# A change to a kernel

A Trainium2 kernel in Tile. Each change is traced through the code before it is run; then its result is given, and at the end why.

## The inputs

From the reference program:

~~~python
D_MODEL = 1024
BATCH = 1
SEQ = 256
DEPTH = 4
DEC_BATCH = 8
DEC_SEQ = 4
PAST_LEN = 2048
PAGE_SIZE = 128
N_MIXERS = 3
N_RET = (DEPTH + 2) // 3
N_SSD = (DEPTH + 1) // 3
N_GDN = DEPTH // 3
RET_HEADS = 4
RET_DK = D_MODEL // RET_HEADS
RET_DV = 2 * RET_DK
RET_QK = RET_HEADS * RET_DK
RET_V = RET_HEADS * RET_DV
RET_IN = 2 * RET_QK + 2 * RET_V
ROPE_BASE = 10000.0
SSD_INNER = 2 * D_MODEL
SSD_HEADDIM = 64
SSD_HEADS = SSD_INNER // SSD_HEADDIM
SSD_GROUPS = 8
SSD_STATE = 128
SSD_CONV_DIM = SSD_INNER + 2 * SSD_GROUPS * SSD_STATE
SSD_IN = SSD_INNER + SSD_CONV_DIM + SSD_HEADS
SSD_NORM_GROUP = SSD_INNER // SSD_GROUPS
GDN_KH = 8
GDN_VH = 16
GDN_DK = 128
GDN_DV = 128
GDN_KD = GDN_KH * GDN_DK
GDN_V = GDN_VH * GDN_DV
GDN_CONV_DIM = 2 * GDN_KD + GDN_V
GDN_IN = GDN_CONV_DIM + GDN_V + 2 * GDN_VH
CONV_W = 4
D_FF = 4 * D_MODEL
CHUNK = 64
RMS_EPS = 1e-6
kernel_name = "hybrid_retention_ssd_gdn_decoder_step"
~~~

The reference program's inputs, by name, type and shape:

~~~text
x_prompt: float32 [1, 256, 1024]
x_sample: float32 [8, 4, 1024]
state_ret: float32 [2, 8, 4, 256, 512]
state_ssd: float32 [1, 8, 32, 64, 128]
state_ssd_conv: float32 [1, 8, 3, 4096]
state_gdn: float32 [1, 8, 16, 128, 128]
state_gdn_conv: float32 [1, 8, 3, 4096]
norm_mix: float32 [4, 1024]
norm_mlp: float32 [4, 1024]
norm_final: float32 [1024]
ret_w_in: float32 [2, 1024, 6144]
ret_w_out: float32 [2, 2048, 1024]
ssd_w_in: float32 [1, 1024, 6176]
ssd_conv_w: float32 [1, 4, 4096]
ssd_conv_b: float32 [1, 4096]
ssd_dt_bias: float32 [1, 32]
ssd_a_log: float32 [1, 32]
ssd_d: float32 [1, 32]
ssd_norm: float32 [1, 2048]
ssd_w_out: float32 [1, 2048, 1024]
gdn_w_in: float32 [1, 1024, 6176]
gdn_conv_w: float32 [1, 4, 4096]
gdn_dt_bias: float32 [1, 16]
gdn_a_log: float32 [1, 16]
gdn_norm: float32 [1, 128]
gdn_w_out: float32 [1, 2048, 1024]
mlp_w_up: float32 [4, 1024, 4096]
mlp_w_down: float32 [4, 4096, 1024]
~~~

## The kernel

This version passes the check below. Parts that the changes do not touch are left out, as marked.

~~~python
import itertools
import numpy as np
from contextlib import ExitStack, nullcontext
import concourse.bass as bass
import concourse.tile as tile
from concourse import mybir
F32 = mybir.dt.float32
F32R = mybir.dt.float32r
I32 = mybir.dt.int32
AF = mybir.ActivationFunctionType
ALU = mybir.AluOpType
PSUM = bass.MemoryType.PSUM
D = 1024
SEQ = 256
DB, DS = 8, 4
NS = DB * DS
T = SEQ + NS
# ... lines 18 to 29 left out
def make_consts():
    f = np.float32
    c = {}
    c["ident"] = np.eye(128, dtype=f)
    half = 128
    inv = (10000.0 ** (-np.arange(half, dtype=np.float64) / half)).astype(f)
    u = np.arange(NS)
    ut, ub = u // DB, u % DB
    pos = np.concatenate([np.arange(SEQ, dtype=f), (ut + PAST).astype(f)]).astype(f)
    ang = (inv[:, None] * pos[None, :]).astype(f).astype(np.float64)
    c["rope"] = np.stack([np.cos(ang), np.sin(ang)], axis=1).astype(f)
    lg = np.log1p(-np.exp2(-5.0 - np.arange(RET_H))).astype(f).astype(np.float64)
    t = np.arange(SEQ)
    dm = np.zeros((RET_H, 128, 416))
    for h in range(RET_H):
        full = np.where(t[None, :] >= t[:, None], np.exp(lg[h] * (t[None, :] - t[:, None])), 0.0) / 16.0
        dm[h, :, 0:256] = full[0:128, :]
        dm[h, :, 256:384] = full[128:, 128:]
        same = (ub[:, None] == ub[None, :]) & (ut[None, :] >= ut[:, None])
        dm[h, :, 384:416] = np.tile(np.where(same, np.exp(lg[h] * (ut[None, :] - ut[:, None])), 0.0) / 16.0, (4, 1))
    c["ret_dm"] = dm.astype(f)
    kw = np.zeros((128, RET_H, 4))
    for h in range(RET_H):
        kw[:, h, 0] = np.exp(lg[h] * (255 - np.arange(128))) / 16.0
        kw[:, h, 1] = np.exp(lg[h] * (127 - np.arange(128))) / 16.0
        kw[:, h, 2] = np.tile(np.exp(lg[h] * (3 - ut)) / 16.0, 4)
    kw[:, :, 3] = np.stack([np.tile(np.exp(lg[h] * (ut + 1)), 4) for h in range(RET_H)], axis=1)
    c["ret_kw"] = kw.astype(f)
    c["g4"] = [float(f(np.exp(lg[h] * 4))) for h in range(RET_H)]
    mb = np.zeros((128, DB))
# ... lines 60 to 62 left out
    mf = np.zeros((DB, NS))
    mf[ub, u] = 1.0
    c["maskf"] = np.broadcast_to(mf.astype(f), (128, DB, NS)).copy()
    sel = np.zeros((128, 2))
# ... lines 67 to 70 left out
    tt = np.arange(128)
# ... lines 72 to 74 left out
    c["ssd_tris"] = np.tile((sb & (ut[:, None] <= ut[None, :])).astype(f), (1, 4))
    c["ssd_trss"] = np.tile((sb & (ut[:, None] > ut[None, :])).astype(f), (1, 4))
    c["ssd_istk"] = np.tile(np.eye(32, dtype=f), (4, 1))
    gm = np.ones((128, 416), f)
    gm[:, 0:128] = gm[:, 160:288] = c["ssd_tri"]
    gm[:, 128:160] = np.tile(c["ssd_tris"][:, 0:32], (4, 1)) / 4.0
    c["ssd_mask"] = gm
    x = np.arange(128)
    c["gdn_gm"] = np.concatenate([x[:, None] <= x[None, :], x[None, :] < x[:, None]], axis=1).astype(f)
# ... lines 84 to 86 left out
    c["gdn_b32"] = sj.astype(f)
    c["gdn_t4i"] = (s4 & (jt[:, None] <= jt[None, :])).astype(f)
    c["gdn_t4s"] = (s4 & (jt[:, None] > jt[None, :])).astype(f)
    x0 = np.zeros((128, 16, 8), f)
    for k in range(8):
        x0[x, 8 * (x % 2) + k, k] = 1.0
    c["gdn_x0"] = x0
    x1 = x % 4 // 2
    y1 = x % 32 // 16
    c["gdn_h16"] = np.concatenate([np.stack([x1 == 0, x1 == 1, np.where(y1 == 0, -1.0, 0.0), 0 * x], axis=1),
                                   y1[:, None] == np.arange(32)[None, :] // 16], axis=1).astype(f)
    lms = [s4 & (jt[:, None] // (2 * n) == jt[None, :] // (2 * n)) & ((jt // n % 2)[:, None] == 1) & ((jt // n % 2)[None, :] == 0)
           for n in (1, 2)]
# ... lines 100 to 105 stand in the diff
            u1[32 * h + u, h % 2, 32 * blk + u] = 1.0
    c["gdn_u1"] = u1
    return c
def run(gen):
    for _ in gen:
        pass
class K:
    def __init__(self, ctx, tc, I, O, C, layers):
        self.tc, self.nc, self.I, self.O, self.C = tc, tc.nc, I, O, C
        self.layers = layers
# ... lines 116 to 127 left out
        def cload(name, shape=None, src=None):
            a = I[name] if src is None else src
            t = self.const.tile(list(a.shape) if shape is None else shape, F32, name="c_" + name)
            nc.sync.dma_start(t, a)
            return t
# ... lines 133 to 137 left out
        with tc.high_priority(1000):
            self.ident = cload("ident")
    def vec_load(self):
        nc, I = self.nc, self.I
        v = self.t128("vecs_tok")
# ... lines 143 to 148 left out
        ps = self.ps("pv")
        nc.tensor.transpose(ps[:, 0:128], v, self.ident)
# ... lines 151 to 156 left out
    def ps(self, name, tag="m"):
        return self.psm.tile([128, 512], F32, name=name, tag=tag, bufs=2 if tag == "s" else 3)
# ... lines 159 to 162 left out
    def dense(self, xh, xl, w, evac, pre=None):
# ... lines 164 to 167 left out
        for c0 in range(0, n, cw):
# ... lines 169 to 178 left out
            for s0 in range(0, cn, sw):
                sn = min(sw, cn - s0)
                hs, ls = [], []
                for kh in range(0, kt, kt // 2):
                    wh = self.wsp.tile([128, kt // 2, sn], F32R, name="wh", tag="wh")
                    wl = self.wsp.tile([128, kt // 2, sn], F32R, name="wl", tag="wl")
                    src = raw[:, kh:kh + kt // 2, s0:s0 + sn]
# ... lines 186 to 192 left out
                for o in range(0, sn, 128):
                    os = slice(o, min(o + 128, sn))
# ... lines 195 to 199 left out
                    po = ps[:os.stop - o]
                    for k in range(kt):
                        nc.tensor.matmul(po, lhsT=hs[k][:, os], rhs=xh[k], start=(k == 0), stop=False)
                        nc.tensor.matmul(po, lhsT=hs[k][:, os], rhs=xl[k], start=False, stop=False)
                        self.last_mm = nc.tensor.matmul(po, lhsT=ls[k][:, os], rhs=xh[k], start=False,
# ... lines 205 to 210 left out
        for wait in chain:
# ... lines 212 to 231 left out
    def rsqrt(self, ms, rows=slice(0, 128)):
# ... lines 233 to 237 left out
    def norm_apply(self, rb):
        nc, nx = self.nc, self.nx
        for k in range(KT):
# ... lines 241 to 245 left out
            nc.scalar.activation(h, t, AF.Copy, scale=g)
# ... lines 247 to 251 left out
    def norm_add(self, k):
# ... lines 253 to 256 left out
        if k == KT - 1:
            sq = self.tf288("sq")
            nc.scalar.activation(sq, x, AF.Square)
            nc.vector.tensor_tensor(out=acc, in0=acc, in1=sq, op=ALU.add)
        if nx["g0"] < 64:
            h = self.xp.tile([128, T], F32R, name=f"xh{k}", tag=f"xh{k}")
            l = self.xp.tile([128, T], F32R, name=f"xl{k}", tag=f"xl{k}")
            nc.scalar.activation(h, x, AF.Copy, scale=g)
# ... lines 265 to 267 left out
        else:
            h = self.xp.tile([128, T], F32, name=f"xg{k}", tag=f"xh{k}")
            l = None
            if k < KT - 1:
                nc.scalar.activation(h, x, AF.Copy, scale=g)
# ... lines 273 to 276 left out
        if k == 0:
            nx["acc"] = self.tmp.tile([128, T], F32, name="acc", tag="acc", bufs=2)
            nc.scalar.activation(nx["acc"], x, AF.Square)
        elif k < KT - 1:
            sq = self.tf288("sq")
            nc.scalar.activation(sq, x, AF.Square)
            nc.gpsimd.tensor_tensor(out=acc, in0=acc, in1=sq, op=ALU.add)
    def tok_rstd(self, acc, n, eps=EPS):
        nc = self.nc
        m = 3 * len(acc)
        ps = self.ps("ps_st", "s")
        for a, ap in enumerate(acc):
            for g, (lo, hi) in enumerate(TOK):
# ... lines 290 to 294 left out
    def bcast(self, r, c):
        nc = self.nc
        ps = self.ps("ps_bc", "s")
        for g, (lo, hi) in enumerate(((0, 128), (128, 256), (256, 288))):
            rhs = self.ident if g < 2 else self.ident[:, 96:128]
# ... lines 300 to 305 left out
        ps = self.bcast(r, 0)
# ... lines 307 to 315 left out
    def run(self):
        nc, tc, I, O = self.nc, self.tc, self.I, self.O
        self.x = [self.xp.tile([128, T], F32, name=f"x{k}", tag=f"x{k}") for k in range(KT)]
        self.late = {"x4": self.xp.tile([128, 4, 2, 128], F32, name="lkv", tag="lkv"),
# ... lines 320 to 323 left out
        with tc.tile_pool(name="inp", bufs=1) as ip:
# ... lines 325 to 327 left out
            with tc.high_priority(1000):
                v = self.t128("norm_tok")[:32]
                nc.sync.dma_start(v, I["norm_mix"].rearrange("l (k p) -> (l k) p", p=128))
                for h in range(4):
                    hs = slice(h * D // 4, (h + 1) * D // 4)
# ... lines 333 to 339 left out
                ps = self.ps("pv")
                nc.tensor.transpose(ps[:, 0:32], v, self.ident[:32, :32])
                nc.vector.tensor_copy(self.vec[:, 0:32], ps[:, 0:32])
            self.norm_start(self.layers[0][2] * 8)
            for k in range(KT):
                ps = self.ps("ps_x")
                ks = slice(k * 128, (k + 1) * 128)
                nc.tensor.transpose(ps[:, 0:128], xt[:, 0, ks], self.ident)
                nc.tensor.transpose(ps[:, 128:256], xt[:, 1, ks], self.ident)
                nc.tensor.transpose(ps[:, 256:288], xs[:, ks], self.ident[:NS, :NS])
# ... lines 350 to 367 left out
        with tc.tile_pool(name="fin", bufs=1) as fp:
# ... lines 369 to 371 left out
            for hlf in range(2):
                hs = slice(hlf * 512, (hlf + 1) * 512)
                for g, (lo, n) in enumerate(((0, 128), (128, 128), (256, 32))):
# ... lines 375 to 378 left out
                    for q in range(4):
                        nc.tensor.transpose(ps[:n, q * 128:(q + 1) * 128], self.nx["h"][4 * hlf + q][:, lo:lo + n],
                                            self.ident)
# ... lines 382 to 385 left out
                    else:
                        nc.scalar.activation(y[:n, g, hs], ps[:n, 0:512], AF.Copy, scale=sc[:n])
# ... lines 388 to 397 left out
        nc, I = self.nc, self.I
# ... lines 399 to 476 left out
        nc.scalar.activation(th, gh, AF.Tanh, scale=0.5)
# ... lines 478 to 480 left out
        nc, tc, I, O, C = self.nc, self.tc, self.I, self.O, self.C
# ... lines 482 to 496 left out
        rp = E(tc.tile_pool(name=f"ret{i}", bufs=1))
# ... lines 498 to 627 left out
                S = rp.tile([128, 2, 2, 512], F32, name="S", tag="S", bufs=2)
# ... lines 629 to 765 left out
    def t128(self, name):
        return self.tmp.tile([128, 128], F32, name=name, tag="t128", bufs=3)
# ... lines 768 to 773 left out
        V = nc.vector
        V.scalar_tensor_tensor(out=a, in0=x, scalar=-1.0, in1=x, op0=ALU.mult, op1=ALU.max)
        nc.scalar.activation(u, a, AF.Exp, scale=-1.0)
        V.tensor_scalar(out=a, in0=u, scalar1=2.0, scalar2=None, op0=ALU.add)
        V.reciprocal(a, a)
        V.tensor_tensor(out=s, in0=u, in1=a, op=ALU.mult)
        V.tensor_tensor(out=s2, in0=s, in1=s, op=ALU.mult)
        V.tensor_scalar(out=p, in0=s2, scalar1=1.0 / 17, scalar2=None, op0=ALU.mult)
        for k in (15, 13, 11, 9, 7, 5, 3):
            V.scalar_tensor_tensor(out=p, in0=p, scalar=1.0 / k, in1=s2, op0=ALU.add, op1=ALU.mult)
        V.scalar_tensor_tensor(out=p, in0=p, scalar=1.0, in1=s, op0=ALU.add, op1=ALU.mult)
        V.tensor_scalar(out=r, in0=x, scalar1=0.0, scalar2=None, op0=ALU.max)
        V.scalar_tensor_tensor(out=r, in0=p, scalar=2.0, in1=r, op0=ALU.mult, op1=ALU.add)
# ... lines 787 to 807 left out
        row = pool.tile([1, sum(a.shape[0] for a in srcs)], F32, name="rows")
# ... lines 809 to 815 left out
        ps = self.ps("ps_row")
        self.nc.tensor.matmul(ps[:, 0:n], lhsT=self.ones[0:1], rhs=row, start=True, stop=True)
        return ps
    def ssd(self, ctx, j, i):
        nc, tc, I, O, C = self.nc, self.tc, self.I, self.O, self.C
# ... lines 821 to 824 left out
        V, A, G, PE = nc.vector, nc.scalar, nc.gpsimd, nc.tensor
        def cload(name):
            a = I[name]
            t = cp.tile(list(a.shape), F32, name="c_" + name)
            nc.sync.dma_start(t, a)
            return t
        tri, trs, tris, trss, istk, gmask = (cload(n) for n in
# ... lines 832 to 834 left out
        row = self.rows_load(cp, [I["ssd_dt_bias"][j], I["ssd_a_log"][j], I["ssd_d"][j]])
# ... lines 836 to 841 left out
        ps = self.rows_bc(row)
        A.copy(dtb, ps[:, 0:32])
        A.activation(nea, ps[:, 32:64], AF.Exp)
        for r in range(2):
            rs = slice(64 * r, 64 * r + 64)
            V.tensor_copy(dsk[rs], ps[rs, 64:96].rearrange("p (q r) -> p r q", r=2)[:, r])
        V.tensor_scalar(out=nea, in0=nea, scalar1=-1.0, scalar2=None, op0=ALU.mult)
        V.tensor_scalar(out=bias, in0=self.vec[:, 72:104], scalar1=0.5, scalar2=None, op0=ALU.mult)
        cw, cb = yield from self.conv_setup(cp, I["ssd_conv_w"][j], I["state_ssd_conv"][j])
        yield
        rp = E(tc.tile_pool(name=f"ssd{i}", bufs=1))
# ... lines 853 to 860 left out
        def bcm(ap, n):
            return ap.unsqueeze(1).broadcast_to([ap.shape[0], n, ap.shape[1]])
        tok = self.gates_tok(rp, xh, xl, w[:, 6144:6176], wg, rb)
        V.tensor_tensor(out=tok, in0=tok, in1=bcm(dtb, 3), op=ALU.add)
# ... lines 865 to 868 left out
        for d in range(4):
            V.tensor_tensor(out=la[:, :, d], in0=dt, in1=bcm(nea, 3), op=ALU.mult)
        la2 = la.rearrange("p g d h -> p g (d h)")
        lab = rp.tile([32, 32, DB], F32, name="lab")
        V.tensor_tensor(out=lab, in0=bc3(la2[0:32, 2, 0:32], DB), in1=bcm(self.maskb[0:32], 32), op=ALU.mult)
        ps = self.ps("ps_ct")
        def mm(o, l, r, start=True, stop=True):
            PE.matmul(o, lhsT=l, rhs=r, start=start, stop=stop)
# ... lines 877 to 898 left out
        ps = self.ps("ps_cT")
# ... lines 900 to 905 left out
        V.scalar_tensor_tensor(out=cts, in0=cth, scalar=self.sel[:, 0:1], in1=ps[:, 0:T], op0=ALU.mult, op1=ALU.add)
# ... lines 907 to 916 left out
        def scan(m):
            u = units[m]
            xs, Bt, Ct = u["xs"], u["B"], u["C"]
            hs = slice(8 * m, 8 * m + 8)
# ... lines 921 to 923 left out
            for tt in range(2):
                ps = self.ps("ps_xt")
                for a in range(4):
                    PE.transpose(ps[:, a * 128:(a + 1) * 128], xs[a][:, tt * 128:(tt + 1) * 128], self.ident)
                V.tensor_tensor(out=xdt[:, tt].rearrange("p (h d) -> p h d", d=64),
                                in0=ps.rearrange("p (h d) -> p h d", d=64), in1=bc3(dt[:, tt, hs], 64), op=ALU.mult)
                G.tensor_tensor(out=xw[:, tt].rearrange("p (h d) -> p h d", d=64),
# ... lines 931 to 933 left out
            for a, src in enumerate(xs + Bt):
                V.tensor_copy(rep[:, a], src[:, SEQ:T].unsqueeze(1).broadcast_to([128, 4, NS]))
            rep2 = rep.rearrange("p a r t -> p a (r t)")
            ps = self.ps("ps_xs")
            for a in range(4):
                PE.transpose(ps[:, a * 128:(a + 1) * 128], rep2[:, a], self.ident)
# ... lines 940 to 945 left out
            G.tensor_tensor(out=xws.rearrange("p (h d) -> p h d", d=64), in0=xds.rearrange("p (h d) -> p h d", d=64),
# ... lines 947 to 951 left out
            for tt in range(2):
                for g in range(2):
                    PE.transpose(ps[:, tt * 256 + g * 128:tt * 256 + (g + 1) * 128], Bt[g][:, tt * 128:(tt + 1) * 128],
                                 self.ident)
            A.copy(btok.rearrange("p a b c -> p (a b c)"), ps)
            ps = self.ps("ps_bs")
            for g in range(2):
                PE.transpose(ps[:, g * 128:(g + 1) * 128], rep2[:, 4 + g], self.ident)
# ... lines 960 to 965 left out
            for g in range(2):
# ... lines 967 to 969 left out
                mm(ps[:, 128:160], rep2[:, 4 + g], Ct[g][:, SEQ:T])
                t = rp.tile([128, 416], F32, name="gm", tag=f"gm{g}")
                V.tensor_tensor(out=t, in0=ps[:, 0:416], in1=gmask, op=ALU.mult)
# ... lines 973 to 975 left out
            for g in range(2):
                cm = rp.tile([128, DB, NS], F32, name="cm", tag="cm")
                G.tensor_tensor(out=cm, in0=bcm(Ct[g][:, SEQ:T], DB), in1=self.maskf, op=ALU.mult)
                bm = rp.tile([128, DB, 128], F32R, name="bm", tag="bm")
                G.tensor_tensor(out=bm, in0=bcm(bst[:, g * 128:(g + 1) * 128], DB), in1=bc3(self.maskb, 128), op=ALU.mult)
                S = [rp.tile([128, DB, 128], F32, name="S", tag="S", bufs=3) for q in range(2)]
# ... lines 982 to 984 left out
                for bq in range(2):
                    sTs = []
                    for bp in (2 * bq, 2 * bq + 1):
                        ps = self.ps("ps_sT", "s")
                        for b in range(2):
                            for q in range(2):
                                PE.transpose(ps[:, (2 * b + q) * 128:(2 * b + q + 1) * 128], S[q][:, 2 * bp + b], self.ident)
# ... lines 992 to 998 left out
                for q in range(2):
                    for bh in range(2):
                        up = self.ps("ps_up")
                        mm(up, xwt[:, (2 * g + q) * 128:(2 * g + q + 1) * 128],
                           bm[:, 4 * bh:4 * bh + 4].rearrange("p b n -> p (b n)"))
                        if bh == 0:
                            for b in range(4):
                                A.activation(S[q][:, 4 * bh + b], S[q][:, 4 * bh + b], AF.Copy,
                                             scale=dec[:, 4 * m + 2 * g + q, 4 * bh + b:4 * bh + b + 1])
                            s4 = S[q][:, 4 * bh:4 * bh + 4].rearrange("p b n -> p (b n)")
                            V.tensor_tensor(out=s4, in0=s4, in1=up, op=ALU.add)
                        else:
                          for b in range(4):
                            V.scalar_tensor_tensor(out=S[q][:, 4 * bh + b], in0=S[q][:, 4 * bh + b],
                                                   scalar=dec[:, 4 * m + 2 * g + q, 4 * bh + b:4 * bh + b + 1],
# ... lines 1014 to 1020 left out
            def decays(pr):
                Ps = []
                for r in range(2):
                    h = 8 * m + 2 * pr + r
# ... lines 1025 to 1027 left out
                    for (o, n, src, gi) in ((160, 128, 0, 0), (0, 128, 128, 1), (128, 32, 256, 2)):
                        A.activation(Et[:, o:o + n], bc[:, src:src + n], AF.Relu, scale=-1.0, bias=ct[:, gi, h:h + 1])
                    A.activation(Et[:, 288:416], bc[:, 128:256], AF.Exp, bias=rc0[:, h:h + 1])
                    A.activation(Et[:, 0:288], Et[:, 0:288], AF.Exp, scale=-1.0)
                    V.tensor_tensor(out=Et, in0=Et, in1=gm[pr // 2], op=ALU.mult)
# ... lines 1033 to 1037 left out
            for pr in range(4):
                nxt = decays(pr + 1) if pr < 3 else None
# ... lines 1040 to 1042 left out
                hd = [(y[64 * r:64 * r + 64], slice(64 * (2 * pr + r), 64 * (2 * pr + r) + 64), P[r]) for r in range(2)]
# ... lines 1044 to 1051 left out
                t = rp.tile([128, T], F32, name="yv", tag=f"yv{pr}")
                V.scalar_tensor_tensor(out=t, in0=xs[pr], scalar=dsk[:, 4 * m + pr:4 * m + pr + 1], in1=y[:, 0:T],
# ... lines 1054 to 1058 left out
            for pr in range(4):
                for tt in range(2):
                    mm(ps[:, pr * 128:(pr + 1) * 128], xw[:, tt, pr * 128:(pr + 1) * 128], btok[:, tt, pr // 2],
# ... lines 1062 to 1073 left out
        def fin(m, ah, al):
            u = units.pop(m)
            acc = []
            for a in range(4):
                y = u["y"][a]
                G.tensor_tensor(out=y, in0=y, in1=u["sg"][a], op=ALU.mult)
                if a % 2 == 0:
                    acc.append(rp.tile([128, T], F32, name="gacc", tag=f"gacc{a}"))
                    A.activation(acc[-1], y, AF.Square)
                else:
                    sq = self.tf288("gsq")
                    A.activation(sq, y, AF.Square)
# ... lines 1086 to 1098 left out
        self.units(proj, scan, gate, fin, I["ssd_w_out"][j], i)
    def gdn(self, ctx, j, i):
        nc, tc, I, O, C = self.nc, self.tc, self.I, self.O, self.C
        E = ctx.enter_context
        cp = E(tc.tile_pool(name=f"gdnc{i}", bufs=1))
        yield
        w = I["gdn_w_in"][j]
        V, A, G, PE = nc.vector, nc.scalar, nc.gpsimd, nc.tensor
        ident = self.ident
        def cload(name):
            a = I[name]
# ... lines 1110 to 1116 stand in the diff
        e2 = cp.tile([128, 16], F32R, name="e2")
        row = self.rows_load(cp, [I["gdn_dt_bias"][j], I["gdn_a_log"][j]])
        dtb = cp.tile([128, 16], F32, name="dtb")
        nea = cp.tile([128, 16], F32, name="nea")
        wg = self.gates_load(cp, w[:, 6144:6176])
        yield
        A.mul(e2, istk[:, 0:16], 0.5)
        ps = self.rows_bc(row)
        A.copy(dtb, ps[:, 0:16])
        A.activation(nea, ps[:, 16:32], AF.Exp)
        V.tensor_scalar(out=nea, in0=nea, scalar1=-1.0, scalar2=None, op0=ALU.mult)
        cw, cb = yield from self.conv_setup(cp, I["gdn_conv_w"][j], I["state_gdn_conv"][j])
        yield
        rp = E(tc.tile_pool(name=f"gdn{i}", bufs=1))
# ... lines 1131 to 1133 left out
        for k, n in enumerate(("ssd_tri", "ssd_trs", "gdn_t4i", "gdn_t4s")):
# ... lines 1135 to 1142 left out
        def bcm(ap, n):
            return ap.unsqueeze(1).broadcast_to([ap.shape[0], n, ap.shape[1]])
        def mm(o, l, r, start=True, stop=True):
            PE.matmul(o, lhsT=l, rhs=r, start=start, stop=stop)
# ... lines 1147 to 1150 left out
        ax = self.t128("ax")[:, 0:48].rearrange("p (g h) -> p g h", g=3)
        A.activation(beta, tok[:, :, 0:16], AF.Tanh, scale=0.5)
        V.tensor_scalar(out=beta, in0=beta, scalar1=0.5, scalar2=0.5, op0=ALU.mult, op1=ALU.add)
        V.tensor_tensor(out=ax, in0=tok[:, :, 16:32], in1=bcm(dtb, 3), op=ALU.add)
        sp = self.softplus(rp, ax.rearrange("p g h -> p (g h)"), 48)
        V.tensor_tensor(out=g, in0=sp.rearrange("p (g h) -> p g h", g=3), in1=bcm(nea, 3), op=ALU.mult)
# ... lines 1157 to 1161 left out
        for q in range(4):
            qs = slice(32 * q, 32 * q + 32)
            V.tensor_copy(g2[qs], g[qs, 2].rearrange("p (m q) -> p q m", q=4)[:, q])
            V.tensor_copy(b2[qs], beta[qs, 2].rearrange("p (m q) -> p q m", q=4)[:, q])
        gb = self.t128("gb")[0:32].rearrange("p (b h) -> p b h", b=DB)
        V.tensor_tensor(out=gb, in0=bcm(g[0:32, 2], DB), in1=bc3(self.maskb[0:32], 16), op=ALU.mult)
        ps = self.ps("ps_gc")
# ... lines 1169 to 1180 left out
        eg1, eg2, ek, ek2 = ge[:, 16:32], ge[:, 32:36], ge[:, 36:68].rearrange("p (t h) -> p t h", t=2), ge[:, 68:72]
        cd = ge[:, 72:88]
        nct = small("nct", 2, 16)
        V.tensor_scalar(out=nct.rearrange("p t h -> p (t h)"), in0=gc[:, 0:32], scalar1=-1.0, scalar2=None, op0=ALU.mult)
        nbe, nbe2 = small("nbe", 16), small("nbe2", 4)
        V.scalar_tensor_tensor(out=nbe, in0=beta[:, 1], scalar=-1.0, in1=eg1, op0=ALU.mult, op1=ALU.mult)
        V.scalar_tensor_tensor(out=nbe2, in0=b2, scalar=-1.0, in1=eg2, op0=ALU.mult, op1=ALU.mult)
        ps = self.ps("ps_cT")
        for tt in range(2):
            mm(ps[:, 128 * tt:128 * tt + 128], gd[:, tt].rearrange("p d h -> p (d h)"), tri)
        cth = rp.tile([128, 256], F32R, name="cth")
        cts = rp.tile([128, 256], F32R, name="cts")
        A.copy(cth, ps[:, 0:256])
        V.scalar_tensor_tensor(out=cts, in0=cth, scalar=self.sel[:, 0:1], in1=ps[:, 0:256], op0=ALU.mult, op1=ALU.add)
        units = {}
        Ye = rp.tile([128, 8, 128], F32, name="Ye")
# ... lines 1197 to 1202 stand in the diff
            tails, tl = [], rp.tile([128, 8, 35], F32, name="tl", tag="tl", bufs=2)
            for (c0, dst) in ((m * 256, [qk[:, 0], qk[:, 1]]), (1024 + m * 256, [qk[:, 2], qk[:, 3]]), (2048 + m * 512, v)):
                yield from self.conv_dense(rp, xh, xl, w[:, c0:c0 + len(dst) * 128], c0 // 128, rb, cw, cb, None, dst, tails, tl)
            units[m] = {"qk": qk, "v": v, "tails": tails}
        def kt(name, tag, bufs, shape=(128, 4, 128)):
            return rp.tile(list(shape), F32, name=name, tag=tag, bufs=bufs)
        def flat(t):
            return t.rearrange("p h y -> p (h y)")
        def prep(m):
            u = units[m]
            qk, v = u["qk"], u["v"]
            Es, qd = [], kt("qd", "qd", 1)
            for kh in range(2):
                ps = self.ps("ps_dif", "s")
                h0 = 4 * m + 2 * kh
                for r in range(2):
                    mm(ps[:, r * 256:(r + 1) * 256], e2[:, h0 + r:h0 + r + 1].broadcast_to([128, 128]), cts)
                Et = rp.tile([128, 2, 2, 128], F32, name="Et", tag=f"Et{kh}")
                pv = ps.rearrange("p (r t y) -> p r t y", r=2, t=2)
# ... lines 1222 to 1233 stand in the diff
            mm(ps[:, 0:32], b32, rb2)
            e1 = rp.tile([128, 32], F32, name="e1", tag="e1")
            V.tensor_scalar(out=e1, in0=ps[:, 0:32], scalar1=gc[:, 32 + m:33 + m], scalar2=None, op0=ALU.subtract)
            A.activation(e1, e1, AF.Abs)
            A.activation(e1, e1, AF.Exp, scale=-1.0)
            self.conv_state(rp, u["tails"], O["p_gdn_conv"][j], O["s_gdn_conv"][j], "on", 2)
            ssq = rp.tile([128, 10], F32, name="ssq", tag="ssq", bufs=2)
            kt_ = kt("ktok", "vn", 1)
            for z in range(2):
                ps = self.ps("ps_qk")
                for tt in range(2):
                    for a in range(2):
                        o = (2 * tt + a) * 128
                        PE.transpose(ps[:, o:o + 128], qk[:, 2 * z + a, tt * 128:(tt + 1) * 128], ident)
                sq = rp.tile([128, 4, 128], F32, name="sq", tag="sq")
                A.activation(flat(sq), ps, AF.Square)
# ... lines 1250 to 1253 left out
            for a in range(2):
                for q in range(4):
                    mm(ps[32 * q:32 * q + 32, a * 128:(a + 1) * 128], qk[:, 2 * a + q // 2, SEQ:T], ident)
            sq = rp.tile([128, 4, 128], F32, name="sq", tag="sq")
            A.activation(flat(sq)[:, 0:256], ps[:, 0:256], AF.Square)
            V.reduce_sum(ssq[:, 8:10], sq[:, 0:2], axis=mybir.AxisListType.X)
            x4 = late["x4"][:, m]
            A.activation(x4[:, 0], ps[:, 128:256], AF.Copy, scale=ek2[:, m:m + 1])
            yield YG[0]
            V.tensor_scalar(out=ssq, in0=ssq, scalar1=EPS, scalar2=None, op0=ALU.add)
            eq = rp.tile([128, 5], F32, name="eq", tag="eq", bufs=2)
            rk2 = rp.tile([128, 5], F32, name="rk2", tag="rk2")
            rk = self.rsqrt(ssq)
            G.tensor_scalar(out=eq[:, 0:4], in0=ssq[:, 0:4], scalar1=128.0 * EPS, scalar2=None, op0=ALU.mult)
            G.tensor_scalar(out=eq[:, 4:5], in0=ssq[:, 8:9], scalar1=128.0 * EPS, scalar2=None, op0=ALU.mult)
            gm = kt("gm", "gm", 1, (128, 2, 2, 256))
            for tt in range(2):
                ps = self.ps("ps_gram")
                ts = slice(tt * 128, tt * 128 + 128)
                for kh in range(2):
                    mm(ps[:, kh * 256:kh * 256 + 256], qk[:, 2 + kh, ts], qk[:, kh:4:2, ts])
                V.tensor_tensor(out=gm[:, tt], in0=ps.rearrange("p (h y) -> p h y", h=2), in1=bcm(gmask, 2), op=ALU.mult)
            ps2 = self.ps("ps_gram2")
            for q in range(4):
                cs = slice(32 * q, 32 * q + 32)
                mm(ps2[cs, 0:64], qk[:, 2 + q // 2, SEQ:T], qk[:, q // 2:4:2, SEQ:T])
# ... lines 1280 to 1284 left out
            ncf = rp.tile([128, 4], F32, name="ncf", tag="ncf", bufs=2)
            hs = slice(4 * m, 4 * m + 4)
# ... lines 1287 to 1292 left out
            V.tensor_tensor(out=ncf.rearrange("p (k r) -> p k r", r=2), in0=nbe[:, hs].rearrange("p (k r) -> p k r", r=2),
                            in1=two(rk2[:, 2:4]), op=ALU.mult)
            sc2 = rp.tile([128, 3], F32, name="sc2", tag="sc2", bufs=2)
            V.tensor_tensor(out=sc2[:, 0:1], in0=b2[:, m:m + 1], in1=rk2[:, 4:5], op=ALU.mult)
            V.tensor_tensor(out=sc2[:, 1:2], in0=b2[:, m:m + 1], in1=rk[:, 9:10], op=ALU.mult)
            V.tensor_tensor(out=sc2[:, 2:3], in0=nbe2[:, m:m + 1], in1=rk2[:, 4:5], op=ALU.mult)
            L = kt("L", "L", 1, (128, 8, 128))
            for h in range(4):
                for tt in range(2):
                    V.scalar_tensor_tensor(out=L[:, 2 * h + tt], in0=Es[h // 2][:, h % 2, tt], scalar=be2[:, tt, h:h + 1],
                                           in1=gm[:, tt, h // 2, 128:256], op0=ALU.mult, op1=ALU.mult)
            Lc = rp.tile([128, 16, 8, 2], F32, name="Lc", tag="Lc")
            for b in range(4):
                bs = slice(32 * b, 32 * b + 32)
                A.copy(Lc[bs].rearrange("p y t s -> p t s y"), L[bs, :, bs].rearrange("p t (s y) -> p t s y", s=2))
            for kh in range(2):
                for r in range(2):
                    G.tensor_tensor(out=Es[kh][:, r], in0=Es[kh][:, r], in1=gm[:, :, kh, 0:128], op=ALU.mult)
# ... lines 1311 to 1314 left out
            V.tensor_scalar(out=Lf, in0=Ls[:, :, 0:16], scalar1=h16[:, 0:1], scalar2=None, op0=ALU.mult)
            V.scalar_tensor_tensor(out=Lf, in0=Ls[:, :, 16:32], scalar=h16[:, 1:2], in1=Lf, op0=ALU.mult, op1=ALU.add)
            X = rp.tile([128, 16, 8], F32, name="X", tag="X")
            V.tensor_copy(X, xi0)
            for i_ in range(15):
                n, kk = 15 - i_, min(i_ + 1, 8)
                t = fb[:, 0:n * kk].rearrange("p (n k) -> p n k", k=kk)
                V.tensor_tensor(out=t, in0=bc3(Lf[:, i_, i_ + 1:16], kk), in1=bcm(X[:, i_, 0:kk], n), op=ALU.mult)
                V.tensor_tensor(out=X[:, i_ + 1:16, 0:kk], in0=X[:, i_ + 1:16, 0:kk], in1=t, op=ALU.subtract)
            Tm = rp.tile([128, 8, 32], F32, name="Tm", tag="Tm")
            V.transpose(Tm.rearrange("p t y -> p (t y)").rearrange("p (l k) -> p k l", k=8),
                        X.rearrange("p r k -> p k r").unsqueeze(2).broadcast_to([128, 8, 2, 16]))
            V.tensor_tensor(out=Tm, in0=Tm, in1=bcm(h16[:, 4:36], 8), op=ALU.mult)
            V.transpose(Yc, Tm)
            ps = self.ps("ps_W5")
            for t in range(8):
                for b in range(4):
                    bs = slice(32 * b, 32 * b + 32)
                    mm(ps[bs, 16 * t:16 * t + 16], L[bs, t, bs], Yc[bs, t, 16:32])
            A.copy(fb[:, 128:256], ps[:, 0:128])
            for t in range(8):
                for b in range(4):
                    bs = slice(32 * b, 32 * b + 32)
                    mm(ps[bs, 128 + 16 * t:144 + 16 * t], Tm[bs, t], W5[bs, t])
            V.scalar_tensor_tensor(out=Yc[:, :, 16:32], in0=ps[:, 128:256].rearrange("p (t y) -> p t y", t=8),
                                   scalar=h16[:, 2:3], in1=Yc[:, :, 16:32], op0=ALU.mult, op1=ALU.add)
            V.transpose(Tm, Yc)
            for b in range(4):
                bs = slice(32 * b, 32 * b + 32)
                A.copy(Ye[bs, :, bs], Yc[bs])
            for b in range(2):
                bs = slice(32 * b, 32 * b + 32)
                G.tensor_copy(T64[bs, :, bs], Tm[bs])
            sm = rp.tile([128, 2, 32], F32, name="sm", tag="sm")
            V.tensor_tensor(out=sm[:, 0], in0=ps2[:, 0:32], in1=i4, op=ALU.mult)
            V.scalar_tensor_tensor(out=sm[:, 1], in0=ps2[:, 32:64], scalar=sc2[:, 0:1], in1=s4, op0=ALU.mult, op1=ALU.mult)
            V.tensor_tensor(out=sm, in0=sm, in1=bcm(e1, 2), op=ALU.mult)
            yield YG[2]
            kd, vbs = kt("kd", "gm", 1, (128, 2, 4, 128)), []
            for tt in range(2):
                G.tensor_tensor(out=kd[:, tt].rearrange("p (k r) y -> p k r y", r=2),
# ... lines 1356 to 1359 left out
                for h in range(4):
                    PE.transpose(ps[:, h * 128:(h + 1) * 128], v[h][:, tt * 128:(tt + 1) * 128], ident)
                vb = kt("vb", "vb", 2)
                for h in range(4):
                    A.activation(vb[:, h], ps[:, h * 128:(h + 1) * 128], AF.Copy, scale=be1[:, tt, h:h + 1])
                vbs.append(vb)
            vb2 = rp.tile([128, 128], F32, name="vb2", tag="vb2")
            ps = self.ps("ps_v2", "s")
            for h in range(4):
                mm(ps[32 * h:32 * h + 32, 0:128], v[h][:, SEQ:T], ident)
            A.activation(vb2, ps[:, 0:128], AF.Copy, scale=sc2[:, 1:2])
            yield YG[3]
            t = self.t128("lm")
            Tm2 = self.t128("T2")
            ps = self.ps("ps_Y2", "s")
            def expand(k, t):
                G.tensor_tensor(out=t.rearrange("p (c y) -> p c y", c=4), in0=bcm(sm[:, 1], 4),
                                in1=lms[:, k].rearrange("p (c y) -> p c y", c=4), op=ALU.mult)
            expand(0, t)
            V.tensor_tensor(out=Tm2, in0=ident, in1=t, op=ALU.subtract)
            PE.transpose(ps[:, 0:128], Tm2, ident)
            yield YG[4]
            Y2 = rp.tile([128, 128], F32, name="Y2", tag="Y2")
            A.copy(Y2, ps[:, 0:128])
            t = self.t128("lm")
            expand(1, t)
            mm(ps[:, 128:256], t, Y2)
            W2 = self.t128("W2")
            A.copy(W2, ps[:, 128:256])
            yield YG[5]
            mm(ps[:, 256:384], Tm2, W2)
            V.tensor_tensor(out=Y2, in0=Y2, in1=ps[:, 256:384], op=ALU.subtract)
# ... lines 1392 to 1439 stand in the diff
            qk, Tm, L, at, qd, ncf, eq = (u[n] for n in ("qk", "Tm", "L", "at", "qd", "ncf", "eq"))
            ps = self.ps("ps_W")
            W = rp.tile([128, 8, 32], F32, name="W", tag="X")
            for t in range(8):
                for c in range(2):
                    mm(ps[64 * c:64 * c + 32, 32 * t:32 * t + 32], L[64 * c + 32:64 * c + 64, t, 64 * c:64 * c + 32],
                       Ye[64 * c + 32:64 * c + 64, t, 64 * c + 32:64 * c + 64])
            for c in range(2):
                lo = slice(64 * c, 64 * c + 32)
                A.mul(flat(W)[lo], ps[lo, 0:256], -1.0)
            yield YG[6]
            ps = self.ps("ps_Q")
            for t in range(8):
                for c in range(2):
                    lo = slice(64 * c, 64 * c + 32)
                    mm(ps[lo, 32 * t:32 * t + 32], Tm[lo, t], W[lo, t])
            for c in range(2):
                lo = slice(64 * c, 64 * c + 32)
# ... lines 1458 to 1461 left out
            for t in range(8):
                mm(ps[0:64, 64 * t:64 * t + 64], L[64:128, t, 0:64], Ye[64:128, t, 64:128])
# ... lines 1464 to 1479 left out
            def state(tt, vn):
                ps = self.ps("ps_S")
                for h in range(4):
                    mm(ps[:, h * 128:(h + 1) * 128], u["kd"][:, tt, h], vn[:, h])
                return ps
            def output(tt, vn, S):
                po = self.ps("ps_o")
                for h in range(4):
                    h_ = slice(h * 128, (h + 1) * 128)
                    if S is not None:
                        mm(po[:, h_], qd[:, h], S[:, h], h == 0, False)
                    mm(po[:, h_], at[h // 2][:, h % 2, tt], vn[:, h], S is None and h == 0, h == 3)
                sq = rp.tile([128, 4, 128], F32, name="sq", tag="sq")
                A.activation(flat(sq), po, AF.Square)
                oo = rp.tile([128, 4], F32, name="oo", tag="oo", bufs=2)
                V.reduce_sum(oo, sq, axis=mybir.AxisListType.X)
                ms = rp.tile([128, 4], F32, name="ms4", tag="ms4", bufs=2)
                V.scalar_tensor_tensor(out=ms.rearrange("p (k r) -> p k r", r=2), in0=oo.rearrange("p (k r) -> p k r", r=2),
                                       scalar=1.0 / 128, in1=bc3(eq[:, 2 * tt:2 * tt + 2], 2), op0=ALU.mult, op1=ALU.add)
                r = self.rsqrt(ms)
                t = kt("on", "on", 2)
                for h in range(4):
                    A.activation(t[:, h], po[:, h * 128:(h + 1) * 128], AF.Copy, scale=r[:, h:h + 1])
                on.append(t)
            vn0 = solve(0, u["vb"][0])
# ... lines 1505 to 1509 left out
            G.tensor_tensor(out=Sd, in0=S1, in1=bc3(cd[:, hs], 128), op=ALU.mult)
# ... lines 1511 to 1513 left out
            for kh in range(2):
                mm(ps[:, kh * 256:kh * 256 + 256], qk[:, 2 + kh, 128:256], flat(S1)[:, kh * 256:kh * 256 + 256])
            r1 = u["vb"][1]
            for h in range(4):
                V.scalar_tensor_tensor(out=r1[:, h], in0=ps[:, h * 128:(h + 1) * 128], scalar=ncf[:, h:h + 1], in1=r1[:, h],
# ... lines 1519 to 1534 left out
        def fin(m, ah, al):
            u = units.pop(m)
            on = u["on"] + [u["on2"]]
            for h in range(4):
                hp = slice(32 * h, 32 * h + 32)
                ps = self.ps("ps_oT")
                PE.transpose(ps[:, 0:128], on[0][:, h], ident)
                PE.transpose(ps[:, 128:256], on[1][:, h], ident)
                PE.matmul(ps[:, 256:288], lhsT=on[2], rhs=ident[:, hp], start=True, stop=True)
# ... lines 1544 to 1553 left out
    def gdn_states(self, pool, j):
        nc, I, O = self.nc, self.I, self.O
        V, A, G, PE = nc.vector, nc.scalar, nc.gpsimd, nc.tensor
        x4, cd = self.late["x4"], self.late["cd"].rearrange("p (b h) -> p b h", b=DB)
# ... lines 1558 to 1560 left out
        def load(hd):
            St = pool.tile([128, DB, 128], F32, name="St", tag="St", bufs=4)
            nc.sync.dma_start(St, I["state_gdn"][j, :, hd].rearrange("b k v -> k b v"))
            Sts.append(St)
# ... lines 1565 to 1567 left out
        for hd in range(GDN_H):
            m, pr, h = hd // 4, hd % 4 // 2, hd % 2
            if hd + 2 < GDN_H:
                load(hd + 2)
            if h == 0:
                hp = slice(64 * pr, 64 * pr + 64)
                ps = self.ps("ps_x4", "s")
                for q in range(2):
                    PE.matmul(ps[:, 256 * q:256 * q + 256], lhsT=u1[hp, q], rhs=x4[hp, m].rearrange("p a k -> p (a k)"),
                              start=True, stop=True)
                pv = ps.rearrange("p (h a k) -> p h a k", h=2, a=2)
# ... lines 1579 to 1582 left out
                V.scalar_tensor_tensor(out=vst, in0=xh4[:, :, 1], scalar=self.sel[:, 0:1], in1=pv[:, :, 1],
                                       op0=ALU.mult, op1=ALU.add)
                V.scalar_tensor_tensor(out=kst, in0=xh4[:, :, 0], scalar=self.sel[:, 1:2], in1=pv[:, :, 0],
# ... lines 1586 to 1588 left out
            G.tensor_tensor(out=vm, in0=vst[:, h].unsqueeze(1).broadcast_to([128, DB, 128]),
                            in1=self.maskb.unsqueeze(2).broadcast_to([128, DB, 128]), op=ALU.mult)
            St = Sts[hd]
            for b in range(DB):
                A.activation(St[:, b], St[:, b], AF.Copy, scale=cd[:, b, hd:hd + 1])
            yield
            for bh in range(2):
                up = self.ps("ps_up", "s")
                PE.matmul(up, lhsT=kst[:, h], rhs=vm[:, 4 * bh:4 * bh + 4].rearrange("p b n -> p (b n)"), start=True,
                          stop=True)
                s4 = St[:, 4 * bh:4 * bh + 4].rearrange("p b n -> p (b n)")
                V.tensor_tensor(out=s4, in0=s4, in1=up, op=ALU.add)
            nc.sync.dma_start(O["s_gdn"][j, :, hd].rearrange("b k v -> k b v"), St)
            yield
OUTS = [
    ("y_prompt", (1, SEQ, D)), ("y_sample", (DB, DS, D)),
# ... lines 1605 to 1612 left out
def kernel(**inputs):
# ... lines 1614 to 1616 left out
    arrays = {n: np.ascontiguousarray(a) for n, a in inputs.items()}
    arrays.update({n: a for n, a in C.items() if isinstance(a, np.ndarray)})
    nc = bacc.Bacc("TRN2", target_bir_lowering=False, num_devices=1)
    I = {n: nc.dram_tensor(n, a.shape, mybir.dt.from_np(a.dtype), kind="ExternalInput").ap()
         for n, a in arrays.items()}
    O = {n: nc.dram_tensor(n, s, F32, kind="ExternalOutput").ap() for n, s in OUTS}
    layers = [(kind, j, i) for i, (kind, j) in enumerate(LAYERS)]
# ... lines 1624 to 1627 left out
~~~

## The check

Each version is built for the chip and then run in the instruction-level simulator with its race detector on. The run must end, and the outputs must be finite and agree with the reference within bounds. A version can fail by a data race, a semaphore race, a deadlock, NaN or inf, wrong values, a read of memory that it has not written, or a refusal by the build. The simulator fills memory that was never written with NaN and refuses most reads of bytes that still belong to an earlier tile. Tile gives a tile its slot at its first write; tiles of one tag take their slots in the order in which the code first writes them, while other ready work may be reordered; a deadlock over slots is found when the kernel is built.

## Change 1, to the kernel above

~~~diff
--- before.py
+++ after.py
@@ -100,6 +100,10 @@
     c["gdn_lms"] = np.stack(lms, axis=1).astype(f)
     same = jx[:, None] == ub[None, :]
     c["gdn_m4"] = np.stack([same & (jt[:, None] <= ut[None, :]), same & (ut[None, :] < jt[:, None])], axis=1).astype(f)
+    pm = np.zeros((128, 2, 128), f)
+    for a in range(2):
+        pm[x, a, 32 * (x % 4) + 16 * (1 - a) + 8 * (x // 32 % 2) + 4 * (x % 8 // 4) + x % 32 // 8] = 1.0
+    c["gdn_pm"] = pm
     u1 = np.zeros((128, 2, 128), f)
     for h in range(4):
         for blk in range(4):
@@ -1110,7 +1114,8 @@
             t = cp.tile(list(a.shape), F32, name="c_" + name)
             nc.sync.dma_start(t, a)
             return t
-        b32, lms, gmask, m4, xi0, h16 = (cload(n) for n in ("gdn_b32", "gdn_lms", "gdn_gm", "gdn_m4", "gdn_x0", "gdn_h16"))
+        b32, lms, gmask, m4, xi0, h16, pm = (cload(n) for n in ("gdn_b32", "gdn_lms", "gdn_gm", "gdn_m4", "gdn_x0",
+                                                                "gdn_h16", "gdn_pm"))
         i4, s4 = m4[:, 0], m4[:, 1]
         istk = cp.tile([128, 16], F32, name="istk")
         nc.sync.dma_start(istk, I["ssd_istk"][:, 0:16])
@@ -1197,6 +1202,8 @@
         G.memset(Ye, 0.0)
         T64 = rp.tile([64, 8, 64], F32, name="T64")
         G.memset(T64, 0.0)
+        Z = rp.tile([128, 2, DB, 40], F32, name="Z")
+        G.memset(Z, 0.0)
         def proj(m):
             qk = rp.tile([128, 4, T], F32, name="qk", tag="qk", bufs=2)
             v = [rp.tile([128, T], F32, name="v", tag=f"v{a}") for a in range(4)]
@@ -1222,12 +1229,17 @@
                 for r in range(2):
                     for tt in range(2):
                         A.activation(Et[:, r, tt], pv[:, r, tt], AF.Abs, bias=nct[:, tt, h0 + r:h0 + r + 1])
-                er = rp.tile([128, 2, 128], F32, name="er", tag="er")
+                er = qd[:, 2 * kh:2 * kh + 2]
                 A.activation(er, pv[:, :, 1], AF.Exp)
                 e_ = Et.rearrange("p r t y -> p (r t y)")
                 A.activation(e_, e_, AF.Exp, scale=-1.0)
-                G.tensor_tensor(out=qd[:, 2 * kh:2 * kh + 2], in0=er, in1=bcm(qk[:, kh, 128:256], 2), op=ALU.mult)
+                G.tensor_tensor(out=er, in0=er, in1=bcm(qk[:, kh, 128:256], 2), op=ALU.mult)
                 Es.append(Et)
+            for pr in range(2):
+                for bh in range(2):
+                    bs = slice(4 * bh, 4 * bh + 4)
+                    G.tensor_copy(Z[:, pr, bs, 8:40].rearrange("p b (a x) -> p b a x", a=2)[:, :, :, bs],
+                                  qk[:, pr:4:2, SEQ:T].rearrange("p a (t b) -> p b a t", b=DB)[:, bs])
             rb2 = rp.tile([128, 32], F32, name="rb2", tag="rb2")
             V.tensor_scalar(out=rb2, in0=i4, scalar1=g2[:, m:m + 1], scalar2=None, op0=ALU.mult)
             ps = self.ps("ps_dif2", "s")
@@ -1392,48 +1404,52 @@
             at2 = rp.tile([128, 128], F32, name="at2", tag="at2")
             G.tensor_tensor(out=at2.rearrange("p (c y) -> p c y", c=4), in0=bcm(sm[:, 0], 4),
                             in1=b32.rearrange("p (c y) -> p c y", c=4), op=ALU.mult)
-            u.update(Tm=Tm, L=L, at=Es, qd=qd, kd=kd, vb=vbs, ncf=ncf, eq=eq, sc2=sc2, Y2=Y2, x4=x4, vb2=vb2, at2=at2)
+            t0, t1 = self.t128("wy"), self.t128("wq")
+            A.activation(t0, Y2, AF.Copy, scale=sc2[:, 2:3])
+            A.activation(t1, ident, AF.Copy, scale=eg2[:, m:m + 1])
+            WQ = rp.tile([128, 2, 2, 64], F32, name="WQ", tag="WQ")
+            ps = self.ps("ps_wq", "s")
+            for pr in range(2):
+                hp = slice(64 * pr, 64 * pr + 64)
+                for a, t in enumerate((t0, t1)):
+                    mm(ps[:, 128 * pr + 64 * a:128 * pr + 64 * a + 64], pm[hp, a], t[hp, hp])
+            A.copy(WQ.rearrange("p r a x -> p (r a x)"), ps[:, 0:256])
+            u.update(WQ=WQ, Tm=Tm, L=L, at=Es, qd=qd, kd=kd, vb=vbs, ncf=ncf, eq=eq, sc2=sc2, Y2=Y2, x4=x4, vb2=vb2, at2=at2)
         def sample(m):
             u = units[m]
             while "x4" not in u:
                 yield None
-            qk, Y2, x4, vb2, at2, sc2, eq = (u[n] for n in ("qk", "Y2", "x4", "vb2", "at2", "sc2", "eq"))
+            Y2, x4, vb2, at2, WQ, eq = (u[n] for n in ("Y2", "x4", "vb2", "at2", "WQ", "eq"))
             on2 = u["on2"] = rp.tile([128, 128], F32, name="on2", tag="on2")
             for pr in range(2):
                 hp = slice(64 * pr, 64 * pr + 64)
                 pT = self.ps("ps_kS", "s")
-                pv = pT[:, 0:128].rearrange("p (h b c) -> p h b c", h=2, b=DB)
                 for h in range(2):
                     St = rp.tile([128, DB, 128], F32, name="St", tag="St", bufs=3)
                     nc.sync.dma_start(St, I["state_gdn"][j, :, 4 * m + 2 * pr + h].rearrange("b k v -> k b v"))
                     for b in range(DB):
-                        mm(pv[:, h, b], St[:, b], qk[:, pr:4:2, SEQ + b:T:DB])
-                    yield 1.8
-                kS = rp.tile([128, 2, 64], F32, name="kS", tag="kS", bufs=2)
-                for a in range(2):
-                    A.copy(kS[:, a].rearrange("p (h t b) -> p h b t", h=2, b=DB), pv[:, :, :, 4 * a:4 * a + 4])
-                pu = self.ps("ps_u2", "s")
-                for a in range(2):
-                    mm(pu[hp, a * 128:(a + 1) * 128], kS[:, a], ident)
-                qo, r2, o2 = (rp.tile([128, 128], F32, name=n_, tag=n_) for n_ in ("qo", "r2", "o2"))
-                V.scalar_tensor_tensor(out=r2[hp], in0=pu[hp, 128:256], scalar=sc2[hp, 2:3], in1=vb2[hp], op0=ALU.mult,
-                                       op1=ALU.add)
-                A.activation(qo[hp], pu[hp, 0:128], AF.Copy, scale=eg2[hp, m:m + 1])
+                        c = 32 * (b % 4)
+                        mm(pT[c:c + 32, 0:128], Z[:, pr, b, 8 - 8 * h:40 - 8 * h], St[:, b], h == 0 and b < 4, h == 1 and b > 3)
+                    yield 1.0
+                kS = rp.tile([128, 128], F32, name="kS", tag="kS", bufs=2)
+                A.copy(kS, pT[:, 0:128])
                 yield 1.0
                 pn = self.ps("ps_n2", "s")
-                mm(pn[hp, 0:128], Y2[hp, hp], r2[hp])
+                mm(pn[hp, 0:128], WQ[:, pr, 0], kS, True, False)
+                mm(pn[hp, 0:128], Y2[hp, hp], vb2[hp], False, True)
                 A.copy(x4[hp, 1], pn[hp, 0:128])
                 yield 1.0
                 po = self.ps("ps_o2", "s")
-                mm(po[hp, 0:128], at2[hp, hp], x4[hp, 1])
-                V.tensor_tensor(out=o2[hp], in0=qo[hp], in1=po[hp, 0:128], op=ALU.add)
+                mm(po[hp, 0:128], WQ[:, pr, 1], kS, True, False)
+                mm(po[hp, 0:128], at2[hp, hp], x4[hp, 1], False, True)
                 yield 1.0
                 oo = rp.tile([128, 1], F32, name="oo1", tag="oo1", bufs=2)
-                A.activation(qo[hp], o2[hp], AF.Square, accum_out=oo[hp])
+                qo = self.t128("qo")
+                A.activation(qo[hp], po[hp, 0:128], AF.Square, accum_out=oo[hp])
                 ms = rp.tile([128, 1], F32, name="ms1", tag="ms1", bufs=2)
                 V.scalar_tensor_tensor(out=ms[hp], in0=oo[hp], scalar=1.0 / 128, in1=eq[hp, 4:5], op0=ALU.mult, op1=ALU.add)
                 r = self.rsqrt(ms, hp)
-                A.activation(on2[hp], o2[hp], AF.Copy, scale=r[hp])
+                A.activation(on2[hp], po[hp, 0:128], AF.Copy, scale=r[hp])
         def loop(m):
             u = units[m]
             hs = slice(4 * m, 4 * m + 4)
~~~

### Trace

1. Hunks in order.
- Constants: `gdn_pm` [128,2,128], one 1.0 per (x, a).
- `cload`: `pm` in `cp`.
- `Z` [128,2,8,40] in `rp`, zeroed once on GpSimd.
- `prep`: `er` becomes a view of `qd`; four GpSimd copies fill `Z` from `qk`.
- End of `prep`: `t0`, `t1` (tag t128, 3 slots), `WQ` [128,2,2,64], PSUM `ps_wq` (tag "s", 2 slots), four matmuls.
- `sample`: 16 matmuls into `pT` quadrants, `kS` [128,128], two-matmul groups into `pn` and `po`; `pu`, `r2`, `o2` removed; `qo` moves to t128; `po` read directly.

2. `er`. ScalarE writes `qd[:, 2kh:2kh+2]`, GpSimd multiplies in place on the same partitions. Tile tracks both accesses on `qd`; values equal the old ones.

3. Layout of `Z`. `Z[:, pr, bs, 8:40]` splits as (a=2, x=16), then `[..., bs]` picks x in 4bh..4bh+3. The source has shape [p, 4, 2, 4] as (b, a, t), matching. The value lands at column 8+16a+4bh+t: bh=0 gives 8..11 (q) and 24..27 (k); bh=1 gives 12..15 and 28..31. `qk[:, pr:4:2]` picks q then k of key head pr. All other columns keep the memset zero, and every m rewrites the same columns.

4. The windows. h=0 reads columns 8:40, h=1 reads 0:32. Output row = 16a+8h+4bh+t, at partition 32(b%4)+row. Example: b=5, h=1, a=1, t=2: column 24+4+2=30, window 0:32, row 30 = 16+8+4+2, partition 32+30=62. The four contributions per quadrant (h, bh) fall on disjoint rows; the rest add zero.

5. Accumulation flags in `pT`. Can a later `start` clear an earlier group? The Trainium skill, "PSUM — Partial Sum Buffer", states that a first matmul clears bits over the bank times the quadrants written, and that groups in different quadrants are independent. h=0, b=0..3 start quadrants 0..3 once each; b=4..7 and all of h=1 accumulate; h=1, b=4..7 stop. Each quadrant gets one start, and it comes first. `A.copy(kS, pT[:, 0:128])` reads 128 partitions, all written. K=128 throughout, a single row tile.

6. `pm` against the token layout. x in `Y2` index is either 32h+8t+b or a permuted form; `jx`, `jt` are defined in lines left out. The old code orders `kS` columns `(h t b)` and adds `vb2[hp]`, whose rows are `32*h` plus token u=8t+b. So x=32h'+8t+b. The formula gives x%4=b%4, x//32%2=h, x%8//4=bh, x%32//8=t, so column = 32(b%4)+16(1-a)+8h+4bh+t. Index a=0 selects the k rows (16), a=1 the q rows, agreeing with step 4: `t0` (Y2) pairs with k, `t1` with q.

7. Algebra. Old: `pn = Y2[hp,hp].T @ (sc*kS_k + vb2)`. New: `WQ[:,pr,0][c,y] = sum_x pm[x,0,c]*sc[x]*Y2[x,y]`, so `WQ.T @ kS` = sum_x sc[x] Y2[x,y] kS_k[x]. Equal. `t1` = diag(eg2) gives the old `qo`. The flattening (r a x) gives offset 128pr+64a, the same as the matmul slices; 0:256 is fully written.

8. Bank use in `ps_wq`. Do the four matmuls share a row tile? pr=0: `pm[0:64, a]`, `t[0:64, 0:64]`, K=64 at partition 0, output 128 partitions, columns 0:64 and 64:128. pr=1: `pm[64:128, a]`, `t[64:128, 64:128]`, K=64 at partition 64, output again all 128 partitions, columns 128:192 and 192:256. One `ps` tile of [128,512] fp32 is one 2 KiB bank. So row tile (0) and row tile (64) write the same bank in all four quadrants, back to back. The Trainium skill, "PSUM — Partial Sum Buffer", states that different row tiles cannot access one bank at once, that software must synchronise them, and that two such writes into one bank and quadrant raised the collision error. The Trainium skill, "TensorE: Matmul & The Clock Gate", states that matmuls start and end in order but that those in distinct row groups run concurrently. Tile gives two TensorE instructions queue order only. No printed line puts a wait between the second matmul (pr=0, a=1) and the third (pr=1, a=0); the third depends only on `t0` and `pm`, both ready already.

9. Contrast with passing code. In `ps_W5`, row tile b writes `ps[bs]`, its own quadrant; in `ps_W`, c=0 writes quadrant 0, c=1 quadrant 2. In `gdn_states`, `u1[hp, q]` takes a fresh `ps_x4` tile per pr. The old `sample` wrote `pn[hp]` from one matmul. None of these printed cases places two row tiles in one bank and quadrant; `ps_wq` does.

10. `pn` and `po` groups. First matmul: `WQ[:, pr, 0]` K=128, M=64, output `pn[hp]`; second: `Y2[hp,hp]` K=64 at rows 64pr, same output. The row ranges overlap with the full-K matmul, so the array rows are shared, but the tile shapes differ inside one accumulation group. Whether this counts as different row tiles the Trainium skill does not say. A possible second conflict, later than step 8.

11. t128 slots. `t`(lm), `Tm2`, `t`(lm), `W2`, then `t0`, `t1`: three slots. `W2` needs the first `lm` released, read by the subtract, done. `t0` needs a release among `Tm2`, second `lm`, `W2`; their last readers are matmuls before the `Y2` subtract that `t0` depends on. `qo` is written once and released. No cycle among the printed lines; `rsqrt` internals are left out.

12. "s" slots. `ps_Y2` is last read by the subtract before `ps_wq` is written. `po` now lives until `on2`, across `rsqrt` and one yield; its readers need no further "s" tile in printed lines. `ps2` has tag "m".

13. `Z` and `WQ` across m. `Z` is one tile; `prep(m+1)` overwrites it, and correctness needs `sample(m)` traced first. The interleaving in `units` is left out; old `sample` read `qk` with two slots, so a value fault is possible there but not shown. Space: `Z` 2560 B, `WQ` 1024 B, `pm` 1024 B, `kS` unchanged, against `er` 1024 B and three 512 B tiles freed; net about 2 KiB, total not formable.

14. Weighing. Indices, flags and algebra hold. The first fault met is in `prep(0)`: the `ps_wq` matmuls from row tiles at 0 and 64 write one bank in the same quadrants with nothing but queue order, on every schedule that issues them adjacent. The mixed-K groups of step 10 and the `Z` reuse rank after it as possible only. Forecast: a PSUM bank conflict reported as a data race.

Verdict before the run: it fails with a data race (chance of passing: 27 in 100).

### Result

The version failed with a data race.

~~~text
PsumBankConflict: PSUM bank conflict (core 0): PE WRITE(ps_wq_14959) and the earlier PE WRITE(ps_wq_14959) both use PSUM bank 7, partitions 0-31, and nothing orders them: the earlier instruction is PE instruction #7699 and engine PE is only synchronized with PE instructions through #7687. PSUM collision: two Tensor Engine matmuls from different row tiles (stationary operands at SBUF partitions 0 and 64, tiling mode 64x128) write the same PSUM bank quadrant (partitions 0-127 and 0-127) without ordering. The PE array runs different row tiles of one tiling mode concurrently; on trn2 this is NRT error 1004 (PSUM_COLLISION) at 4 or more fp32 columns per matmul and silently wrong sums at 1-2 columns.
Prior Instruction I-14961 :  PE Matmult wait:S[Activation_49]>=1464 out=[dt.float32@ps_wq_14959_set+64:[[512, 128], [1, 64]]] in=[dt.float32@wq_14955_set:[[128, 64], [1, 64]], dt.float32@c_gdn_pm_11535_set+128:[[256, 64], [1, 128]]] start_tensor_calc=True stop_tensor_calc=True tile_size=(64, 128) tile_position=(0, 0) 
Current Instruction I-14962 :  PE Matmult out=[dt.float32@ps_wq_14959_set+128:[[512, 128], [1, 64]]] in=[dt.float32@wy_14954_set+8256:[[128, 64], [1, 64]], dt.float32@c_gdn_pm_11535_set+16384:[[256, 64], [1, 128]]] start_tensor_calc=True stop_tensor_calc=True tile_size=(64, 128) tile_position=(64, 0) 
~~~

## Trying a fix

Step 8 found this fault. I-14961 is its second `ps_wq` matmul (pr=0, a=1, rhs `wq`, tile_position (0, 0)); I-14962 is its third (pr=1, a=0, rhs `wy`, tile_position (64, 0)). Both write bank 7; PE is synchronized only through #7687, short of #7699.

~~~diff
--- before.py
+++ after.py
@@ -1413,5 +1413,5 @@
                 hp = slice(64 * pr, 64 * pr + 64)
                 for a, t in enumerate((t0, t1)):
-                    mm(ps[:, 128 * pr + 64 * a:128 * pr + 64 * a + 64], pm[hp, a], t[hp, hp])
+                    mm(ps[:, 128 * pr + 64 * a:128 * pr + 64 * a + 64], pm[:, a], t[:, hp])
             A.copy(WQ.rearrange("p r a x -> p (r a x)"), ps[:, 0:256])
             u.update(WQ=WQ, Tm=Tm, L=L, at=Es, qd=qd, kd=kd, vb=vbs, ncf=ncf, eq=eq, sc2=sc2, Y2=Y2, x4=x4, vb2=vb2, at2=at2)
~~~

All four `ps_wq` matmuls now contract 128 partitions in one row tile, so queue order suffices, with no extra slot or byte. The added rows contribute zero if `t0` and `t1` are block diagonal: `t1` is scaled `ident`; for `Y2` this is likely, since its masks rest on the left-out `s4`. The mixed row counts in `pn` and `po`, and the overwriting of `Z` by the next `prep`, remain the main risks. Chance of passing: 70 in 100.

The patched version passed the check.

The pass bears out the cause. The patch cures the fault: all four `ps_wq` matmuls start at partition 0 with K=128, and `WQ` and its later use are kept. It gives up the 64-row operands, not a wait. That `Y2` is zero outside its diagonal blocks was guessed from the left-out `s4`; the agreeing simulated values support it. The patched version was not run on a chip.

## Why change 1 failed

The rule that decides the case is in the message and in the Trainium skill, "PSUM — Partial Sum Buffer": different row tiles of one tiling mode may not write one bank and quadrant unordered. Disjoint columns do not help. On a chip, 64 columns per matmul is above the message's threshold for error 1004.

Before the change no `ps_wq` existed: `sample` scaled in `r2` and `qo`, and its `pu` matmuls took the full-height `kS` and `ident`.

The trace in hindsight. Step 8 decided it and named the exact pair; the forecast of the verdict was right.

Step 10's doubt: the patched version keeps the K=128 and K=64 matmuls in `pn` and `po`, and the check accepts them; the message, like the PSUM page that step 8 cites, speaks of row tiles of one tiling mode. Step 13's doubt: `Z` is unchanged in the patched version, whose values agree in the simulator.

Step 6 inferred the token layout with `jx`, `jt` left out; steps 11 to 13 rested on unseen `rsqrt` and `units`. Step 14's "`prep(0)`" is likely; the message does not name m.

To carry over. When new matmuls slice their operands to K below 128 at different start partitions, list bank and quadrant of each output: two row tiles of one tiling mode in the same bank and quadrant can collide even on disjoint columns unless a wait or an explicit drain orders them; queue order alone does not.
